# A change to a kernel

A Trainium2 kernel in raw Bass. Each change is traced through the code before it is run; then its result is given, and at the end why.

## The inputs

From the reference program:

~~~python
D_MODEL = 1024
BATCH = 1
SEQ = 512
DEPTH = 2
GRID_W = 64
CTX_LEN = 256
N_EVEN = (DEPTH + 1) // 2
N_ODD = DEPTH // 2
N_MOD = 6
ATT_WIDTH = D_MODEL // 2
HY_WIDTH = D_MODEL - ATT_WIDTH
ATT_V_DIM = 128
ATT_HEADS = ATT_WIDTH // ATT_V_DIM
ATT_QK_DIM = ATT_V_DIM // 2
Q_COLS = ATT_HEADS * 2 * ATT_QK_DIM
K_COLS = ATT_HEADS * 2 * ATT_QK_DIM
V_COLS = ATT_HEADS * ATT_V_DIM
KV_START = Q_COLS
HY_START = Q_COLS + K_COLS + V_COLS
HY_COLS = 3 * HY_WIDTH
IN_COLS = HY_START + HY_COLS
Q_BLOCK = 128
ROPE_BASE = 10000.0
HY_POS_EMB = 33
HY_FILTER_HIDDEN = 64
HY_SHORT_CONV = 3
HY_DECAY_TARGET = 1e-2
HY_FAST_DECAY_PCT = 0.3
HY_SLOW_DECAY_PCT = 1.5
HY_FILTER_STD = 0.005
POOL_WINDOWS = (2, 4, 8, 16)
POOL_GROUPS = len(POOL_WINDOWS)
POOL_GROUP_DIM = D_MODEL // POOL_GROUPS
D_FF = 4 * D_MODEL
NORM_EPS = 1e-6
SUBLN_EPS = 1e-5
LRU_WIDTH = D_MODEL
LRU_BLOCKS = 8
LRU_BLOCK_W = LRU_WIDTH // LRU_BLOCKS
CONV_W = 4
LRU_C = 8.0
MLA_HEADS = 8
QK_NOPE = 128
QK_ROPE = 64
def setup_inputs(seed=0):
    out = dict(first_inputs(seed))
    for name, value in second_inputs(seed + 1).items():
        if name != "x":
            out[name + "_2"] = value
    return out
def setup_inputs(seed=0):
    import zlib
    import numpy as np
    out = dict(_drawn_inputs(seed))
    spreads = {}
    factors = {'norm1_g': 3.292,
     'mix_b_out': 6.543,
     'lam_q1': 7.462,
     'lam_k1': 3.005,
     'lam_q2': 8.0,
     'lam_k2': 6.724,
     'subln_g': 5.003,
     'hy_conv_b': 8.0,
     'hy_pos_b1': 8.0,
     'hy_freq1': 8.0,
     'hy_pos_b2': 7.807,
     'hy_freq2': 8.0,
     'pool_scale': 4.847,
     'conv_b_2': 4.994,
     'lru_ba_2': 47.095,
     'lru_bx_2': 21.934,
     'q_norm_g_2': 8.0,
     'kv_norm_g_2': 8.0,
     'final_norm_g_2': 26.456}
    for name, (base, spread) in spreads.items():
        noise = np.random.default_rng([zlib.crc32(name.encode()), seed]).standard_normal(out[name].shape)
        drawn = base * np.exp(spread * noise) if base else spread * noise
        out[name] = jnp.asarray(drawn.astype(out[name].dtype))
    for name, factor in factors.items():
        out[name] = (out[name] * factor).astype(out[name].dtype)
    return out
~~~

## The kernel

This version passes the check below. Parts that the changes do not touch are left out, as marked.

~~~python
import math
import numpy as np
import concourse.bass as bass
from concourse import mybir
D, T, C = 1024, 512, 256
P = 128
KD = D // P
FF = 4 * D
F2 = -(-8 * D // (3 * 256)) * 256
SLOT = 2048
RING = 3
ADA_COLS = 384
# ... lines 13 to 15 left out
MODS_N = 6 * D // P
LATE_AT = CTX_ADA_N * ADA_COLS // P
LATE_N = MODS_N - LATE_AT
HALF1 = FF // P // 2
HALF2 = F2 // P // 2
HEADS1, HEADS2 = 4, 8
KEYS1 = T + C
# ... lines 23 to 28 left out
def pool_cols(i):
    return slice(POOL_COLS * i, min(POOL_COLS * (i + 1), T))
# ... lines 31 to 67 left out
def make_stages():
    stages, slot, evac, staged, taken = [], 0, 0, 0, 0
    for i, s in enumerate(_STAGES):
        st = Stage(i, *s)
        st.slot0, st.evac0, st.staged0, st.taken0 = slot, evac, staged, taken
# ... lines 73 to 77 left out
    columns = [(0, LATE_AT + n, n) for n in range(LATE_N)]
    late = [(i, s) for i in range(4) for s in range(stages[i].slots)]
    for (i, s), count in zip(late, (1, 1, 3, 3, 5, 5, 3, 3, 3, 2, 1)):
# ... lines 81 to 83 left out
    for n, first in enumerate((5, 9, 18)):
        section = [(st, s) for st in stages[first:first + 4] for s in range(st.slots)][1:-1]
        for i, (st, s) in enumerate(section):
            at, to = (MODS_N * j // len(section) for j in (i, i + 1))
            st.ada[s] = [(n + 1, m, LATE_N + n * MODS_N + m) for m in range(at, to)]
    return stages
class Site:
    def __init__(self, index, st, shift, apart):
        self.index, self.st, self.g0 = index, st, st.slot0
# ... lines 93 to 96 left out
        self.sem = ctx.enter_context(nc.semaphore(name))
        self.step, self.raised, self.seen = step, 0, {}
    def next(self, me, n=1):
        self.seen[me.name] = self.seen.get(me.name, 0) + n
# ... lines 101 to 104 left out
        self.done = Signal(nc, ctx, f"{name}_done")
    def count(self, ins, sig):
        sig.raised += 1
        self.last = (sig, sig.raised)
        return ins
    def own(self):
        sig, n = self.last
        return sig.sem, n * sig.step
def build(nc, a, out):
# ... lines 114 to 118 left out
    with ctx:
        base0 = (nc.sbuf_base + 31) // 32 * 32
        total = (nc.sbuf_bytes_remaining - 64) // 4
        ctx.enter_context(nc.sbuf_tensor("slab", [P, total], f32))
        cursor = [base0]
        def place(name, shape, dt=f32, at=None):
            size = 4 * int(np.prod(shape[1:]))
            where = cursor[0] if at is None else at
            if at is None:
                cursor[0] += (size + 31) // 32 * 32
                assert cursor[0] <= base0 + 4 * total, (name, cursor[0])
            return nc.alloc_sbuf_tensor_at(name, list(shape), dt, offset=where)
# ... lines 131 to 136 left out
        xz_at = cursor[0]
        xz = place("x_mod", [P, KD, T])
        xl = place("x_lo", [P, KD, T], f32r, at=xz_at)
        pool_x = place("pool_x", [P, KD, T], at=first_at)
        pool_w = place("pool_w", [P, 4, T], at=xz_at + 4 * 4 * T)
        pool_acc = place("pool_acc", [P, 2, T], at=xz_at)
# ... lines 143 to 151 left out
        big = place("big", [P, 32, T])
# ... lines 153 to 184 left out
        ch = place("ctx_hi", [P, KD, C], f32r, at=small_at)
        cz = place("ctx_mod", [P, KD, C], at=small_at + 4 * KD * C)
        cl = place("ctx_lo", [P, KD, C], f32r, at=small_at + 4 * KD * C)
# ... lines 188 to 193 left out
        ps = ctx.enter_context(nc.psum_tensor("psum", [P, 8, T], f32))
        def B(i, n=T):
            return ps[:, i, 0:n]
# ... lines 197 to 199 left out
        def S(name, step=1):
            if name not in signals:
                signals[name] = Signal(nc, ctx, name, step)
            return signals[name]
        def L(name):
            return S(name, 16)
        w_loaded = [L("w_loaded%d" % r) for r in range(RING)]
        w_hi_ready, w_split = S("w_hi_ready"), S("w_split")
        slots = [(st, s) for st in stages for s in range(st.slots)]
        taken, hid_hi_ready = S("taken"), S("hid_hi_ready")
        slot_done = S("slot_done")
        evacuated = S("evacuated")
        staging_used = S("staging_used")
        x_ready = S("x_ready")
        ada_loaded = [L("ada_loaded0"), L("ada_loaded1"), L("ada_loaded2")]
        ada_third = big[:, 26:28, :].rearrange("p a t -> p (a t)")
        def ada_place(n):
            if n < LATE_N:
                b, nth = n % 3, n // 3 + 1
            else:
                b, nth = n % 2, LATE_N // 3 + (n - LATE_N) // 2 + 1
            return ada_third if b == 2 else ada_w[:, b, :], ada_loaded[b], nth
        first_rows = first_home[:, :, :]
        first_loaded = [L("first_loaded%d" % b) for b in range(ADA_DEEP)]
        first_w = big[:, 4:28, :].rearrange("p a t -> p (a t)").rearrange("p (b h n) -> p b h n", b=ADA_DEEP, h=2)
        ada_used, ada_cols, ada_read = S("ada_used"), S("ada_cols"), S("ada_read")
        mixed, mlp1, mlp2 = stages[0:5], stages[5:9], stages[9:13]
        apart = (0, 1, mixed[4].slot0, mixed[4].slot0 + 1)
        hybrid = [stages[13:22], stages[22:31]]
        sites = [Site(n, *x) for n, x in enumerate((
            (mlp1[0], (0, 24), True), (mlp2[0], (1, 24), False),
            (hybrid[0][0], (0, 0), False), (hybrid[0][5], (0, 24), True),
            (hybrid[1][0], (1, 0), False), (hybrid[1][5], (1, 24), True)))]
        site_of = {x.g0: x for x in sites}
        merged = sites[2]
        x_used, scaled = S("x_used"), S("scaled")
        part_squared, part_hi = S("part_squared"), S("part_hi")
        sum_added = S("sum_added")
        alone = {0: (hid_h[:, 8:16, :], hid_l[:, 8:16, :])}
        alone[3] = alone[5] = (hid_l[:, 0:8, :], hid_l[:, 8:16, :])
        def unscaled(site):
            return alone[site.index] if site.apart else (xh, xl)
        first_sum, first_root = staging[:, 0, :], small[:, 4, :]
        engines = {n: Engine(nc, ctx, n) for n in ("sync", "scalar", "tensor", "vector", "gpsimd")}
        KT1 = big[:, 4:10, :].rearrange("p a t -> p (a t)").rearrange("p (h n) -> p h n", h=HEADS1)
        def four(x):
            return x.rearrange("p a t -> p (a t)").rearrange("p (t n) -> p t n", t=4)
        QK2 = ([small[:, 0, :], small[:, 1, :], small[:, 2, :], small[:, 3, :], rstd[:]],
               [big[:, 19 + n, :] for n in range(5)])
        V2 = (four(staging), four(big[:, 28:30, :]))
        first_norms = {T: (t1[:], rstd[:]), C: (big[:, 31, 0:C], staging[:, 0, 0:C])}
        tanh_of = [big[:, 16 + n, :] for n in range(4)]
        gate_in = [big[:, 20 + n, :] for n in range(4)]
        decay_of = [big[:, 28 + n, :] for n in range(4)]
        gate_of = (big[:, 16, :], big[:, 17, :])
        GATE_PARTS = 4
        GATE_STEP = 3 * KD // GATE_PARTS
        head_h = place("head_hi", [P, HEADS2, T], f32r, at=big_at)
        head_l = place("head_lo", [P, HEADS2, T], f32r, at=big_at + 4 * HEADS2 * T)
        rope_keys = (big[:, 27, :], big[:, 18, :])
        latent2 = staging[:, 1, :]
        exp_rows = (big[:, 30, :], big[:, 31, :], sq[:, 0, :])
        steps2 = 4 * HEADS2
        def proj_bank(pair, o):
            return 7 if pair == 0 and o % 2 else 0
        w_q = extra[:, 4:6, :].rearrange("p a t -> p (a t)")[:, 0:768].rearrange("p (k n) -> p k n", k=2)
# ... lines 266 to 271 stand in the diff
            return e.rearrange("p a t -> p (a t)")[:, 0:KEYS1]
        other1 = extra[:, 3:6, :].rearrange("p a t -> p (a t)")[:, 0:KEYS1]
        ring_in = [raw[:, r, :].rearrange("p (a t) -> p a t", a=4) for r in range(RING)]
        decay, dft_in, dft_back = ring_in
        u_cols, u_spec = ring_f[:, 0], (ring_f[:, 1], ring_f[:, 2])
        taps_diff = xz[:, 4:8, :]
        hidden1, hidden2 = big[:, 27, 0:256], big[:, 31, 0:256]
        filter_w = staging
        k_spec = ([small[:, 6, :], small[:, 7, :], staging[:, 0, :], staging[:, 1, :]], [big[:, 27 + f, :] for f in range(4)])
        uses1 = [("angle", 0), ("u", 0, 0, 0), ("u", 0, 0, 1), ("u", 0, 1, 0), ("angle", 1), ("u", 0, 1, 1)]
        uses1 += [("u", 1, f, odd) for f in range(2) for odd in range(2)]
        uses1 += [("tap", t, half) for t in range(4) for half in range(2)]
        uses1 += [("k", part, f, odd) for f in range(2) for part in range(2) for odd in range(2)]
        odd_parts = {("u", part, f): big[:, 28 + f, :] for part in range(2) for f in range(2)}
        odd_parts.update({("k", part, f): ring_f[:, 0, 2 * f + part] for part in range(2) for f in range(2)})
        BEHIND = {9: [("sums", 0, 0)], 10: [("sums", 1, 0)], 11: [("product", 0, 0), ("sums", 0, 1)],
                  12: [("product", 0, 1), ("sums", 1, 1)], 13: [("times", 0), ("product", 1, 0)], 14: [("product", 1, 1)],
                  15: [("times", 1)]}
        fill_at = {}
        def fill_of(n):
            return uses1[2 * n:2 * n + 2] if 2 * n < len(uses1) else (None, None)
        for n, (hd, q) in enumerate(steps1):
            for name in (*fill_of(n), ("osum", hd - 1) if hd and q == 1 else None):
                if name:
                    fill_at[name] = len(fill_at) + 1
        fill_at["osum", HEADS1 - 1] = len(fill_at) + 1
        pool_band = small[:, 0:5, :].rearrange("p a t -> p (a t)")[:, 0:len(POOL) * POOL_N * POOL_COLS]
        pool_band = pool_band.rearrange("p (g i n) -> p g i n", g=len(POOL), i=POOL_N)
        pool_z = big[:, 16:26, :].rearrange("p a t -> p (a t)").rearrange("p (i n) -> p i n", i=POOL_N)
        pool_banks = ((1, 3, 4), (0, 2, 7))
        pool_shift = big[:, 26:28, :].rearrange("p a t -> p (a t)")
        pool_roots = cols[:, 16:16 + POOL_N]
        block = ctx.enter_context(nc.Block())
        @block.sync
        def _(eng):
            me = engines["sync"]
            me.e = eng
            def load(dst, src, sig):
                me.count(eng.dma_start(dst, src).then_inc(L(sig).sem, 16), L(sig))
            def load_first_ada(n):
                b = n % ADA_DEEP
                if n >= ADA_DEEP:
                    eng.wait_ge(ada_cols.sem, n - ADA_DEEP + 1)
                for half in range(2):
                    eng.dma_start(first_w[:, b, half, :], a["ada_first"][2 * n + half]).then_inc(first_loaded[b].sem, 16)
            def load_slot(st, s):
                g = st.slot0 + s
                if g >= RING:
                    eng.wait_ge(slot_done.sem, g - RING + 1)
                eng.dma_start(raw[:, g % RING, 0:st.floats], a["w%d" % st.index][s]).then_inc(w_loaded[g % RING].sem, 16)
            def load_stage(st, first=0):
                for s in range(first, st.slots):
                    load_slot(st, s)
            load(vec[:], a["vec"], "vec_loaded")
            load_first_ada(0)
            for half in range(2):
                k4 = slice(4 * half, 4 * half + 4)
                load(h[:, k4, :], a["xT"].rearrange("(k p) t -> p k t", p=P)[:, k4, :], "x_loaded%d" % half)
            load(big[:, 0:4, :].rearrange("p a (b t) -> p (a b) t", t=C),
# ... lines 331 to 333 left out
            load_slot(mixed[0], 0)
            for n in range(ADA_DEEP, CTX_ADA_N):
                load_first_ada(n)
            load_slot(mixed[0], 1)
# ... lines 338 to 340 left out
            load_slot(mixed[1], 0)
            load(ident[:], a["ident"], "ident_loaded")
            load(causal[:], a["causal"], "causal_loaded")
            load_stage(mixed[1], 1)
            load_stage(mixed[2])
            hy, out1 = mixed[3], mixed[4]
# ... lines 347 to 351 left out
            eng.wait_ge(slot_done.sem, hy.slot0 + 4)
            load(decay, a["decay"].rearrange("(k p) t -> p k t", p=P), "decay_loaded")
            eng.wait_ge(slot_done.sem, hy.slot0 + 5)
            load(dft_in, a["dft_in"].rearrange("(k p) f -> p k f", p=P), "dft_loaded")
            eng.wait_ge(slot_done.sem, hy.slot0 + 6)
            load(dft_back, a["dft_back"].rearrange("k p t -> p k t"), "dft_back_loaded")
            eng.wait_ge(staging_used.sem, out1.staged0)
# ... lines 359 to 366 left out
            load_stage(out1, 2)
            load_slot(mlp1[0], 0)
            load_slot(mlp1[0], 1)
            load_slot(mlp1[0], 2)
            load_slot(mlp1[0], 3)
            load(small[:, 4, :].bitcast(i32), a["pos2"], "pos2_loaded")
            load_stage(mlp1[0], 4)
            load_stage(mlp1[1])
            eng.wait_ge(S("angles2").sem, 1)
            load(small[:, 0:5, :].rearrange("p a t -> p (a t)")[:, 0:len(POOL) * POOL_N * POOL_COLS], a["pool_band"], "pool_loaded")
            load_stage(mlp1[2])
            for s in range(4):
                load_slot(mlp1[3], s)
            load(pool_w[:], a["pool_w"].rearrange("p (a n) -> p a n", a=4), "pool_w_loaded")
            load_stage(mlp1[3], 4)
            load_slot(mlp2[0], 0)
            load_slot(mlp2[0], 1)
            eng.wait_ge(slot_done.sem, stages[9].slot0)
            eng.wait_ge(ada_read.sem, LATE_N + MODS_N)
            load(cond_row[:], a["c2_row"], "row_loaded")
            for st in mlp2:
                load_stage(st, 2 if st is mlp2[0] else 0)
            for l in range(2):
                load_slot(hybrid[l][0], 0)
                load_slot(hybrid[l][0], 1)
                load_slot(hybrid[l][0], 2)
                load(small[:, 0:4, :], a["lru_w"][l].rearrange("p (a n) -> p a n", a=4), "lru_loaded")
                load_stage(hybrid[l][0], 3)
                load_stage(hybrid[l][1])
                load_stage(hybrid[l][2])
                gate, out2 = hybrid[l][3], hybrid[l][4]
                def load_pair(pair):
                    if pair:
                        eng.wait_ge(S("proj_out").sem, 9 * (4 * l + pair))
                    load(w_q, a["w_uq"][l, pair].rearrange("k p n -> p k n"), "proj_loaded")
                    load(w_k, a["w_ukv"][l, pair, :, 0:256], "proj_loaded")
                    load(w_v, a["w_ukv"][l, pair, :, 256:512], "proj_loaded")
                load_slot(gate, 0)
                load_slot(gate, 1)
                load_pair(0)
                load_slot(gate, 2)
                load_pair(1)
                load_slot(gate, 3)
                load_pair(2)
                load_slot(out2, 0)
                load_pair(3)
                load_slot(out2, 1)
                load_stage(out2, 2)
                if l == 0:
                    eng.wait_ge(S("values2").sem, HEADS2)
                    load(cond_row[:], a["c2_row"], "row_loaded")
                for st in hybrid[l][5:]:
                    load_stage(st)
            for k in range(KD):
                eng.wait_ge(S("out_ready").sem, k + 1)
                load(out[k * P:(k + 1) * P, :], h[:, k, :], "stored")
            eng.wait_ge(L("stored").sem, 16 * (KD))
        @block.gpsimd
        def _(eng):
# ... lines 426 to 437 stand in the diff
                                eng.wait_ge(ada_read.sem, n - 2 if n < LATE_N else n - 1)
                            place_of_n, loaded, _ = ada_place(n)
                            eng.dma_start(place_of_n, a["ada%d" % layer][m - LATE_AT if layer == 0 else m]).then_inc(loaded.sem, 16)
            def mirrored(part, f):
                eng.wait_ge(S("fill_read").sem, fill_at["u", part, f, 1])
                plus, minus = (u_spec[part][:, 2 * f + i, :] for i in range(2))
                odd = odd_parts["u", part, f]
                me.count(g.tensor_tensor(plus, minus, odd, ALU.add).then_inc(me.done.sem, 1), me.done)
                eng.wait_ge(*me.own())
# ... lines 447 to 452 stand in the diff
            def lru_inputs(l):
                for t in range(KD):
                    eng.wait_ge(S("m_ready").sem, KD * l + t + 1)
                    b = extra[:, t % 4, :]
                    me.count(g.tensor_tensor(b, b, big[:, t, :], ALU.mult).then_inc(S("input_scaled").sem, 1), S("input_scaled"))
            load_columns(stages[5:13])
            lru_inputs(0)
            load_columns(stages[13:])
            lru_inputs(1)
        @block.tensor
        def _(eng):
            me = engines["tensor"]
            me.e = eng
            mm = nc.tensor.matmul
            def banks_free(g):
                st, s = slots[g]
                if g in site_of:
                    eng.wait_ge(scaled.sem, 2 * site_of[g].index + 2)
                elif st.takes:
                    eng.wait_ge(taken.sem, st.taken0 + (s + 1) * st.takes)
                else:
                    eng.wait_ge(evacuated.sem, st.evac0 + (s + 1) * st.outs)
            def three(o, w_h, w_l, x_h, x_l, first, last):
                mm(o, w_h, x_h, start=first, stop=False)
                mm(o, w_h, x_l, start=False, stop=False)
                return mm(o, w_l, x_h, start=False, stop=last)
            def slot(st, s, x_h, x_l, wait_k=None, x_read=None, order=None):
                g = st.slot0 + s
                r, b = g % 2, g % RING
                eng.wait_ge(w_split.sem, g + 1)
                if g >= 2:
                    banks_free(g - 2)
                if st.name == "v":
                    for o in range(KEYS1 // P):
                        dst = ps[:, 2 * r + (0, 1, 4)[o // 2], (o % 2) * 256:(o % 2) * 256 + 256]
                        for k in range(st.kt):
                            w = slice(k * 256, k * 256 + 256)
                            t = slice(o * P, o * P + P) if o < 4 else slice((o - 4) * P, (o - 3) * P)
                            t_h, t_l = (x_h[:, k, t], x_l[:, k, t]) if o < 4 else (ch[:, k, t], cl[:, k, t])
                            ins = three(dst, t_h, t_l, wh[:, b, w], wl[:, b, w], k == 0, k == st.kt - 1)
                else:
                    order = order or range(st.kt)
                    for k in order:
                        if wait_k:
                            wait_k(k)
                        for m in range(st.mt):
                            w = slice((k * st.mt + m) * P, (k * st.mt + m + 1) * P)
                            ends = (k == order[0], k == order[-1])
                            ins = three(B(2 * r + m), wh[:, b, w], wl[:, b, w], x_h[:, k, :], x_l[:, k, :], *ends)
                            if st.name == "k":
                                ins = three(B(4 + 2 * r + m, C), wh[:, b, w], wl[:, b, w], ch[:, k, :], cl[:, k, :], *ends)
                        if x_read and k < st.kt - 1:
                            ins.then_inc(x_read.sem, 1)
                ins.then_inc(slot_done.sem, 1)
            def next_k(k):
                eng.wait_ge(x_ready.sem, x_ready.next(me))
            def first_ada(n):
                eng.wait_ge(first_loaded[n % ADA_DEEP].sem, 32 * (n // ADA_DEEP + 1))
                for kk in range(KD):
                    q, at = 32 * (kk % 4), kk % 4 * ADA_COLS
                    ins = mm(ps[q:q + 2, n, 0:ADA_COLS], sc2[:, kk, :], first_w[:, n % ADA_DEEP, kk // 4, at:at + ADA_COLS],
                             start=kk < 4, stop=kk >= 4, tile_position=(0, q))
                ins.then_inc(ada_cols.sem, 1)
            def turn(n):
                eng.wait_ge(ada_used.sem, n + 1)
                for t in range(3):
                    ins = mm(ps[:, 6, 8 + 6 * n + 2 * t:10 + 6 * n + 2 * t], first_rows[:, n, t * P:(t + 1) * P],
                             V("group_sum", 0, 2), start=True, stop=True)
                return ins
            def row_sums(site=None):
                eng.wait_ge(sum_added.sem, sum_added.next(me, 2 * (KD - 1) if site is merged else KD - 1))
                if site is merged:
                    mm(B(6), ones[:], t1[:], start=True, stop=False)
                    mm(B(6), eps_ones[:], first_sum, start=False, stop=True)
                    ins = mm(B(5), ones[:], first_sum, start=True, stop=True)
                else:
                    ins = mm(B(6), ones[:], t1[:], start=True, stop=True)
                me.count(ins.then_inc(S("ssq_ready").sem, 1), S("ssq_ready"))
            def shift_columns(site):
                eng.wait_ge(S("shift_summed").sem, site.index + 1)
                for o in range(2):
                    ins = mm(ps[:, 4, o:o + 1], shift_acc[:, o * P:(o + 1) * P], ones[:, 0:1], start=True, stop=True)
                ins.then_inc(S("shift_cols").sem, 1)
            def products(st, x_h, x_l, first_waits=True):
                site = site_of.get(st.slot0)
                for s in range(st.slots):
                    if site and s == 0:
                        def next_part(k):
                            if k == 3:
                                row_sums(site)
                            next_k(k)
                        shift_columns(site)
                        slot(st, s, *unscaled(site), next_part, x_used)
                    else:
                        slot(st, s, x_h, x_l, next_k if s == bool(site) and first_waits else None,
                             order=(0, 1, 2, 4, 3, 5, 6, 7) if s == 0 and st is mixed[4] else None)
            def mlp(section):
                for n, st in enumerate(section):
                    if st.kt == KD:
                        products(st, xh, xl, first_waits=n == 0)
                    else:
                        products(st, hid_h, hid_l)
            def first_sum_of(n):
                eng.wait_ge(S("sq_summed").sem, 1 if n == T else 2)
                mm(B(6 if n == T else 7, n), ones[:], first_norms[n][0], start=True, stop=True).then_inc(S("first_summed").sem, 1)
            eng.wait_ge(S("consts_ready").sem, S("consts_ready").next(me))
            me.count(mm(ps[:, 6, 0:2], ones[0:64, :], lamp[0:64, :], start=True, stop=True).then_inc(S("lam_sums").sem, 1), S("lam_sums"))
            eng.wait_ge(S("silu_ready").sem, S("silu_ready").next(me))
            first_ada(0)
            first_sum_of(T)
            first_ada(1)
            first_sum_of(C)
            turn(0)
            for n in range(2, CTX_ADA_N):
                first_ada(n)
                turn(n - 1)
            me.count(turn(CTX_ADA_N - 1).then_inc(S("ada_turned").sem, 1), S("ada_turned"))
            products(mixed[0], xh, xl)
            products(mixed[1], xh, xl)
            products(mixed[2], xh, xl, False)
# ... lines 573 to 584 stand in the diff
                eng.wait_ge(S("head1").sem, hd)
                for j in range(KEYS1 // P):
                    ins = mm(B(6), big[:, 10 + j, hd * P:(hd + 1) * P], small[:, j, :], start=j == 0, stop=j == 5)
                me.count(ins.then_inc(S("values1").sem, 1), S("values1"))
            def osum1():
                eng.wait_ge(S("osq1").sem, S("osq1").next(me))
                fill_free()
                filled(mm(B(7), ones[:], sq[:, 0, :], start=True, stop=True))
            def fill_free():
                eng.wait_ge(S("fill_read").sem, S("fill_out").raised)
            def filled(ins):
                me.count(ins.then_inc(S("fill_out").sem, 1), S("fill_out"))
            def turn_u(j):
                parts = big[:, 20 + j, :].rearrange("p (i two) -> p two i", two=2)
                for t in range(4):
                    ins = nc.tensor.transpose(ps[:, 4 + j, t * P:(t + 1) * P], parts[:, t // 2, t % 2 * P:(t % 2 + 1) * P], ident[:])
                me.count(ins.then_inc(S("u_turns").sem, 1), S("u_turns"))
            def filter_layer(n):
                fill_free()
                if n == 0:
                    eng.wait_ge(L("filter_loaded").sem, L("filter_loaded").next(me, 4))
                    for r in range(2):
                        ins = mm(ps[64 * r:64 * r + 64, 7, 0:256], small[0:33, 6, 0:64], small[0:33, 7, r * 256:(r + 1) * 256],
                                 start=True, stop=True, tile_position=(0, 64 * r))
                else:
                    eng.wait_ge(S("sines").sem, 1)
                    for r in range(2):
                        rows = slice(64 * r, 64 * r + 64)
                        ins = mm(ps[rows, 7, 0:256], small[rows, 6, 64:128], hidden1[rows, :],
                                 start=True, stop=True, tile_position=(64 * r, 64 * r))
                filled(ins)
            def taps(t, half):
                fill_free()
                if t == 0 and half == 0:
                    eng.wait_ge(L("filter_w_loaded").sem, L("filter_w_loaded").next(me, 2))
                    eng.wait_ge(S("sines").sem, 2)
                rows = slice(64 * (t // 2), 64 * (t // 2) + 64)
                filled(mm(B(7), hidden2[rows, t % 2 * P:(t % 2 + 1) * P], filter_w[rows, half, :], start=True, stop=True))
            def spectrum(of, part, f, odd):
                fill_free()
                if of == "u":
                    if (part, f, odd) == (0, 0, 0):
                        eng.wait_ge(L("dft_loaded").sem, L("dft_loaded").next(me))
                    src = u_cols
                else:
                    eng.wait_ge(S("taps_used").sem, 4)
                    src = taps_diff if part else taps_sum
                at = 256 * part + f * P
                for t in (2 * odd, 2 * odd + 1):
                    ins = mm(B(7), dft_in[:, t, at:at + P], src[:, t, :], start=t % 2 == 0, stop=t % 2 == 1)
                filled(ins)
            def fill(use):
                if use is None:
                    return
                if use[0] == "angle":
                    filter_layer(use[1])
                elif use[0] == "tap":
                    taps(use[1], use[2])
                else:
                    spectrum(*use)
            def back(j):
# ... lines 646 to 650 left out
                for odd in range(2):
                    at = slice(256 * odd, 256 * odd + 256)
                    for i in range(4):
                        f, part = i // 2, i % 2
                        ins = mm(ps[:, 2 + j, at], k_spec[part][2 * f + odd][:, j * P:(j + 1) * P], dft_back[:, i, at],
                                 start=i == 0, stop=i == 3)
                me.count(ins.then_inc(S("conv_out").sem, 1), S("conv_out"))
            eng.wait_ge(staging_used.sem, mixed[3].staged0)
            eng.wait_ge(evacuated.sem, mixed[4].evac0)
            scores1(0)
# ... lines 661 to 663 left out
            for n, (hd, q) in enumerate(steps1):
                if n + 1 < len(steps1):
                    scores1(n + 1, (0,))
# ... lines 667 to 669 left out
                if n + 1 < len(steps1):
                    scores1(n + 1, (1,))
# ... lines 672 to 675 left out
                for j in range(KEYS1 // P):
                    ins = nc.tensor.transpose(ps[:, 4 + j // 4, (j % 4) * P:(j % 4 + 1) * P],
# ... lines 678 to 682 left out
            values1(HEADS1 - 1)
# ... lines 684 to 687 left out
            products(mixed[4], xh, xl)
# ... lines 689 to 692 left out
            for j in range(2):
                mm(B(5 + j), ones[:], pool_acc[:, j, :], start=True, stop=True).then_inc(S("pool_shift_out").sem, 1)
            def pool_mix(g):
# ... lines 696 to 698 left out
                for i in range(POOL_N):
                    for k in range(2):
                        ins = mm(ps[:, pool_banks[g % 2][i // 2], i % 2 * 256:i % 2 * 256 + 256],
# ... lines 702 to 705 left out
            def pool_sums():
                eng.wait_ge(sum_added.sem, sum_added.next(me, KD - 1))
                eng.wait_ge(S("pool_shift_read").sem, 2)
                for i in range(POOL_N):
                    ins = mm(ps[:, 5, i:i + 1], t1[:, pool_from(i):pool_from(i) + P], ones[:, 0:1], start=True, stop=True)
                me.count(ins.then_inc(S("ssq_ready").sem, 1), S("ssq_ready"))
            def pool_window(n):
# ... lines 713 to 715 left out
                for i in range(POOL_N):
                    to = pool_cols(i)
                    ins = mm(ps[:, 5 + n % 2, to], pool_z[:, i, n * P:(n + 1) * P], pool_band[:, g, i, 0:to.stop - to.start],
# ... lines 719 to 728 left out
            for l in range(2):
# ... lines 730 to 732 left out
                for n, (st, s) in enumerate(gates):
                    if n < KD // 2:
                        for t in (2 * n, 2 * n + 1):
# ... lines 736 to 739 left out
                            mm(B(bank), LRU_W[:, t, :], big[:, t, :], start=True, stop=True)
                            mm(B(bank + 1), LRU_W[:, 8 + t, :], big[:, t, :], start=True, stop=True).then_inc(S("gates_out").sem, 1)
                    if n == KD // 2:
                        eng.wait_ge(S("gates_read").sem, KD * (l + 1))
                        eng.wait_ge(S("latents_squared").sem, l + 1)
                        for k in range(2):
                            mm(B(4), ones[:], sq[:, k, :], start=k == 0, stop=k == 1)
                        mm(B(5), ones[:], latent2, start=True, stop=True).then_inc(S("latents_summed").sem, 1)
# ... lines 748 to 751 left out
                def proj2(pair, o):
# ... lines 753 to 758 left out
                    if o < 3:
                        for k in range(2):
                            ins = mm(B(bank), w_q[:, k, o * P:(o + 1) * P], big[:, 24 + k, :],
                                     start=k == 0, stop=k == 1)
                    elif o < 5:
                        ins = mm(B(bank), w_k[:, (o - 3) * P:(o - 2) * P], big[:, 26, :], start=True, stop=True)
                    else:
                        t = o - 5
                        ins = mm(B(bank, 256), big[:, 26, t * P:(t + 1) * P], w_v, start=True, stop=True)
                    me.count(ins.then_inc(S("proj_out").sem, 1), S("proj_out"))
                def scores2(i):
# ... lines 770 to 777 left out
                    mm(dst, qk[hd][:, q * P:keys], qk[3 + hd][:, 0:keys], start=True, stop=False)
                    mm(dst, qk[2][:, q * P:keys], rope_keys[hd][:, 0:keys], start=False, stop=False)
                    mm(ps[:, 2 + n % 3, q * P:keys], ident_b, causal_b, start=False, stop=True).then_inc(S("scores2").sem, 1)
                def values2(hd):
# ... lines 782 to 786 left out
                    for j in range(4):
                        ins = mm(ps[:, 7, j * P:T], v2[:, j, hd % 2 * P:(hd % 2 + 1) * P], extra[:, j, j * P:T],
                                 start=j == 0, stop=j == 3)
                    ins.then_inc(S("values2").sem, 1)
                def gate_part(n):
                    m, part = n // GATE_PARTS, n % GATE_PARTS
                    g, o = hybrid[l][3].slot0 + m // 2, m % 2
# ... lines 794 to 797 left out
                    for i in range(GATE_STEP * part, GATE_STEP * (part + 1)):
                        k, which = i // 3, i % 3
                        w = slice((2 * k + o) * P, (2 * k + o + 1) * P)
                        ins = mm(B(1), (wl if which == 2 else wh)[:, g % RING, w], (xl if which == 1 else xh)[:, k, :],
                                 start=i == 0, stop=i == 3 * KD - 1)
                    if part == GATE_PARTS - 1:
                        ins.then_inc(slot_done.sem if o else S("gate_half").sem, 1)
# ... lines 805 to 809 left out
                for i in range(steps2):
# ... lines 811 to 824 left out
                    for j in range(q + 1):
                        ins = nc.tensor.transpose(ps[:, 5 + n % 2, j * P:(j + 1) * P],
# ... lines 827 to 834 left out
        def _(eng):
# ... lines 836 to 848 left out
            def row_copy(n):
                eng.wait_ge(ada_cols.sem, n + 1)
                act(first_rows[:, n, :], ps[:, n, 0:ADA_COLS], ACT.Copy).then_inc(ada_used.sem, 1)
# ... lines 852 to 886 left out
            def scaled_his(site):
# ... lines 888 to 890 left out
                for k in range(KD):
                    eng.wait_ge(S("y_ready").sem, S("y_ready").next(me))
                    if site.apart:
                        eng.wait_ge(slot_done.sem, site.g0)
                    elif k < KD - 1:
                        eng.wait_ge(x_used.sem, (KD - 1) * site.index + k + 1)
                    else:
                        eng.wait_ge(slot_done.sem, site.g0 + 1)
# ... lines 899 to 906 left out
            def split_ahead(st, s):
                g = st.slot0 + s + 2
                if g < len(slots) and g not in apart and g - 2 not in site_of:
                    split_hi(g)
            def evacuate(st, s, fn):
                g = st.slot0 + s
                split_ahead(st, s)
                if g not in site_of:
                    eng.wait_ge(slot_done.sem, g + 1)
                for o in range(st.outs):
                    q = st.staged0 + s * st.outs + o
                    if st.staged and q >= 2:
                        eng.wait_ge(staging_used.sem, q - 1)
# ... lines 920 to 932 left out
            def mlp(section, site=None):
                for st in section:
                    if st is section[-1]:
                        ready_root()
                    for s in range(st.slots):
                        g, r = st.slot0 + s, (st.slot0 + s) % 2
# ... lines 939 to 943 left out
                        elif st.name == "up":
                            if g not in site_of:
                                eng.wait_ge(slot_done.sem, g + 1)
                            for o in range(2):
                                q = st.staged0 + 2 * s + o
                                eng.wait_ge(staging_used.sem, q - 1)
# ... lines 950 to 956 left out
                        elif st.name == "gateup":
                            if g in site_of:
                                ins = act(staging[:, s % 2, :], sq[:, 0, :], ACT.Silu, bias=shift_out[:, 0:1])
                            else:
                                eng.wait_ge(slot_done.sem, g + 1)
# ... lines 962 to 974 left out
            me.count(act(lame, ps[:, 6, 0:2], ACT.Exp).then_inc(S("lam_exp").sem, 1), S("lam_exp"))
            eng.wait_ge(*me.own())
            ctx_in = big[:, 0:4, :].rearrange("p a (b t) -> p (a b) t", t=C)
            first_squares([h[:, k, :] for k in range(KD)], T, 0, {0: "x_loaded0", 4: "x_loaded1"})
            first_squares([ctx_in[:, k, :] for k in range(KD)], C, KD - 1, {0: "ctx_loaded"})
            first_scale(T, 6, 1)
            row_copy(0)
            first_scale(C, 7, 2)
# ... lines 983 to 992 left out
            stage(mixed[0], lambda s, o, r, dst: act(dst, B(2 * r + o), ident_f, bias=q_bias[:, 2 * s + o:2 * s + o + 1],
                                                     scale=64 ** -0.5))
            stage(mixed[1], lambda s, o, r, dst: act(
                dst[:, 0:T if o < 2 else C], B(2 * r + o) if o < 2 else B(4 + 2 * r + o - 2, C), ident_f,
                bias=V("mix_b_in", 4 + 2 * s + o % 2)))
            stage(mixed[2], lambda s, o, r, dst: act(
                dst[:, 0:256], ps[:, 2 * r + (0, 1, 4)[o // 2], (o % 2) * 256:(o % 2) * 256 + 256], ACT.Copy))
            stage(mixed[3], lambda s, o, r, dst: act(dst, B(2 * r + o), ident_f, bias=V("mix_b_in", 12 + 2 * s + o)))
            def exps1(n, use=None):
                for c in range(2):
# ... lines 1003 to 1011 left out
                    me.count(act(dst, ps[:, 2 * c:2 * c + 2, :].rearrange("p a t -> p (a t)")[:, 0:KEYS1],
# ... lines 1013 to 1022 left out
                me.count(act(rstd[:], B(7), ACT.Sqrt, bias=eps5, scale=1.0 / P).then_inc(S("fill_read").sem, 1), S("fill_read"))
                eng.wait_ge(S("fill_read").sem, fill_at["osum", hd])
# ... lines 1025 to 1041 left out
                act(dst, B(7), ACT.Copy).then_inc(S("fill_read").sem, 1)
                eng.wait_ge(S("fill_read").sem, fill_at[use])
# ... lines 1044 to 1050 left out
            for n, (hd, q) in enumerate(steps1):
# ... lines 1052 to 1056 left out
                me.count(act(small[:, 0:6, q * P:(q + 1) * P],
                                        ps[:, 4:6, :].rearrange("p a t -> p (a t)")[:, 0:KEYS1].rearrange("p (j t) -> p j t", t=P),
# ... lines 1059 to 1067 left out
                if n == len(steps1) - 2:
                    eng.wait_ge(S("filter_sums").sem, 4)
                    split_hi(mixed[4].slot0)
            osq1(HEADS1 - 1)
            oroot1(HEADS1 - 1)
            eng.wait_ge(S("product_ready").sem, 2)
            split_hi(mixed[4].slot0 + 1)
# ... lines 1075 to 1077 left out
            for s in range(mixed[4].slots):
                evacuate(mixed[4], s, lambda s, o, r, dst: act(dst, B(2 * r + o), ident_f, bias=bias_out[:, 2 * s + o:2 * s + o + 1]))
                for m in (2 * s, 2 * s + 1):
                    eng.wait_ge(staging_used.sem, mixed[4].staged0 + m + 1)
# ... lines 1082 to 1089 left out
            me.count(act(pool_roots, ps[:, 5, 0:POOL_N], ACT.Sqrt, bias=eps6, scale=1.0 / D).then_inc(S("root_ready").sem, 1), S("root_ready"))
# ... lines 1091 to 1095 left out
            for l in range(2):
# ... lines 1097 to 1114 left out
                def latent_squares():
                    eng.wait_ge(evacuated.sem, hybrid[l][2].evac0)
                    eng.wait_ge(staging_used.sem, hybrid[l][0].staged0 + KD)
# ... lines 1118 to 1152 left out
                def gate_take(m):
                    g = hybrid[l][3].slot0 + m // 2
                    if m % 2:
                        eng.wait_ge(slot_done.sem, g + 1)
# ... lines 1157 to 1172 left out
                for i in range(steps2):
# ... lines 1174 to 1181 left out
                    if i % 8 == 2:
                        split_hi(hybrid[l][3].slot0 + 2 + i // 8)
# ... lines 1184 to 1200 left out
        def _(eng):
# ... lines 1202 to 1278 left out
            def scale_tiles(site):
# ... lines 1280 to 1282 left out
                me.count(v.tensor_copy(shift_out[:], ps[:, 4, 0:2]).then_inc(me.done.sem, 1), me.done)
                eng.wait_ge(*me.own())
                split_lo(site.g0 + 2)
                eng.wait_ge(slot_done.sem, site.g0 + 1)
# ... lines 1287 to 1329 left out
            def split_ahead(st, s):
                g = st.slot0 + s + 2
# ... lines 1332 to 1335 left out
            def staged(st, s, o, fn):
                if o == 0:
                    split_ahead(st, s)
                q = st.staged0 + s * st.outs + o
                eng.wait_ge(evacuated.sem, st.evac0 + s * st.outs + o + 1)
                fn(staging[:, q % 2, :], q)
                eng.wait_ge(staging_used.sem, q + 1)
            def used(ins, q, wait=False):
                ins.then_inc(staging_used.sem, 1)
                me.last = (staging_used, q + 1)
                if wait:
                    eng.wait_ge(staging_used.sem, q + 1)
# ... lines 1348 to 1378 left out
            def mlp(section, gate, next_gain, site=None):
                buf, col = gate
                for st in section:
                    if st is section[-1]:
                        next_gain()
                    for s in range(st.slots):
                        g, r = st.slot0 + s, (st.slot0 + s) % 2
                        split_ahead(st, s)
                        if st.name == "up":
                            for o in range(2):
                                q, k = st.staged0 + 2 * s + o, 2 * s + o
# ... lines 1390 to 1406 left out
                        else:
                            eng.wait_ge(slot_done.sem, g + 1)
# ... lines 1409 to 1435 left out
            def add_out2(st, l, site):
                for s in range(st.slots):
                    g, r = st.slot0 + s, (st.slot0 + s) % 2
# ... lines 1439 to 1444 left out
                    eng.wait_ge(slot_done.sem, g + 1)
# ... lines 1446 to 1463 left out
            me.count(v.memset(ps[:, 0:CTX_ADA_N, 0:ADA_COLS], 0.0).then_inc(me.done.sem, 1), me.done)
# ... lines 1465 to 1531 left out
            ctx_in = big[:, 0:4, :].rearrange("p a (b t) -> p (a b) t", t=C)
            x_mod, ctx_mod = [xz[:, k, :] for k in range(KD)], [cz[:, k, :] for k in range(KD)]
            summed(KD, T)
            summed(KD, C)
            normed(h_tiles, T, x_mod)
            normed([ctx_in[:, k, :] for k in range(KD)], C, ctx_mod)
            split_lo(0)
            eng.wait_ge(S("ada_turned").sem, S("ada_turned").next(me))
            turned = ps[:, 6, 8:8 + 6 * CTX_ADA_N].rearrange("p (m b) -> p m b", b=2)
# ... lines 1541 to 1552 left out
            for s in range(2):
                for o in range(2):
                    staged(mixed[0], s, o, lambda x, q: used(rope(big[:, 2 * s + o, :], x, big[:, 28, :], big[:, 29, :]), q))
                modulation(mixed[0], s)
            for s in range(2):
                for o in range(4):
                    hd = 2 * s + o % 2
                    if o < 2:
                        staged(mixed[1], s, o, lambda x, q: used(rope(KT1[:, hd, 0:T], x, big[:, 28, :], big[:, 29, :]), q))
                    else:
                        staged(mixed[1], s, o, lambda x, q: used(v.tensor_copy(KT1[:, hd, T:KEYS1], x[:, 0:C]), q))
                modulation(mixed[1], s)
            for s in range(2):
                for o in range(6):
                    c = slice(s * 256, s * 256 + 256)
                    staged(mixed[2], s, o, lambda x, q: used(
                        v.tensor_tensor(big[:, 10 + o, c], x[:, 0:256], big[:, 30, c], ALU.add), q))
                modulation(mixed[2], s)
            def max1(n, parts=(0, 1)):
                for c in parts:
                    at = 2 * (n % 2) + c
                    eng.wait_ge(S("scores1").sem, S("scores1").next(me))
                    me.count(v.reduce_max(negmax[:, at:at + 1], ps[:, 2 * c:2 * c + 2, :].rearrange("p a t -> p (a t)")[:, 0:KEYS1], AX,
                                          negate=True).then_inc(S("negmax1").sem, 1), S("negmax1"))
                    eng.wait_ge(*me.own())
            for s in range(6):
                for o in range(2):
# ... lines 1580 to 1593 left out
                    staged(mixed[3], s, o, conv)
                modulation(mixed[3], s)
# ... lines 1596 to 1620 left out
                                ALU.mult, ALU.add).then_inc(S("fill_read").sem, 1)
                eng.wait_ge(S("fill_read").sem, fill_at["angle", n])
# ... lines 1623 to 1629 left out
                v.tensor_tensor(to, B(7), decay[:, t, :], ALU.mult).then_inc(S("fill_read").sem, 1)
                eng.wait_ge(S("fill_read").sem, fill_at["tap", t, half])
# ... lines 1632 to 1639 left out
                eng.wait_ge(S("fill_read").sem, fill_at["k", part, f, 1])
# ... lines 1641 to 1693 left out
            split_lo(mixed[4].slot0)
# ... lines 1695 to 1706 left out
            head1(HEADS1 - 1)
            for j in range(1, 4):
                long_conv(j)
            split_lo(mixed[4].slot0 + 1)
            eng.wait_ge(ada_read.sem, LATE_N)
# ... lines 1712 to 1719 left out
            add_out(mixed[4], (0, 16), sites[0])
            scale_tiles(sites[0])
            def pool_gains():
                eng.wait_ge(ada_read.sem, LATE_N + 16)
                gains(gain[:, :], mods[:, 1, 8:16], V("norm1_g1", 0, 8))
            mlp(mlp1, (0, 40), pool_gains)
            eng.wait_ge(ada_read.sem, LATE_N + MODS_N)
# ... lines 1727 to 1734 left out
            def pool_turn(g):
                for i in range(POOL_N):
                    eng.wait_ge(S("pool_mixed").sem, 3 * g + i // 2 + 1)
                    at = slice(i % 2 * 256, i % 2 * 256 + 256)
                    me.count(v.scalar_tensor_tensor(pool_z[:, i, g * 256:(g + 1) * 256], ps[:, pool_banks[g % 2][i // 2], at],
# ... lines 1740 to 1754 left out
            def merged_gains():
                eng.wait_ge(ada_read.sem, LATE_N + MODS_N + 16)
# ... lines 1757 to 1760 left out
            for l in range(2):
                eng.wait_ge(ada_read.sem, LATE_N + (2 + l) * MODS_N)
# ... lines 1763 to 1857 left out
                for i in range(steps2):
# ... lines 1859 to 1867 left out
                    if i % 8 == 2:
                        split_lo(hybrid[l][3].slot0 + 2 + i // 8)
# ... lines 1870 to 1878 left out
                def lru_gains():
                    eng.wait_ge(ada_read.sem, LATE_N + 2 * MODS_N + 16)
# ... lines 1881 to 1895 left out
def layouts(i):
# ... lines 1897 to 1935 left out
    for n in range(2):
        w1, w2 = i["mlp_w1"][n], i["mlp_w2"][n]
        for half in range(2):
            r = slice(half * FF // 2, (half + 1) * FF // 2)
# ... lines 1940 to 1946 left out
        both = np.stack([gate.reshape(D, F2 // P, P), up.reshape(D, F2 // P, P)], 2).reshape(D, 2 * F2)
# ... lines 1948 to 1988 left out
        .reshape(2, P, 384) for q in range(4)]) for n in range(2)]))
# ... lines 1990 to 2005 left out
~~~

## The check

Each version is built for the chip and then run in the instruction-level simulator with its race detector on. The run must end, and the outputs must be finite and agree with the reference within bounds. A version can fail by a data race, a semaphore race, a deadlock, NaN or inf, wrong values, a read of memory that it has not written, or a refusal by the build. The simulator fills memory that was never written with NaN and refuses most reads of bytes that still belong to an earlier tile.

## Change 1, to the kernel above

~~~diff
--- before.py
+++ after.py
@@ -266,6 +266,7 @@
         w_k, w_v = extra[:, 5, 256:512], shift_acc[:, :]
         ahead = {2: (0, 1), 3: (2, None), 4: (3, 4), 5: (5, None), 6: (6, 7), 7: (8, None)}
         LRU_W = small[:, 0:4, :].rearrange("p a t -> p (a t)").rearrange("p (g n) -> p g n", g=16)
+        q_second = [big[:, 30, :]] + [place("q_second%d" % hd, [P, T], at=xz_at + 4 * hd * T)[:] for hd in range(1, HEADS1)]
         steps1 = [(hd, q) for hd in range(HEADS1) for q in range(T // P)]
         def rows1(n):
             e = big[:, 24:27, :] if n % 2 == 0 else extra[:, 0:3, :]
@@ -426,12 +427,25 @@
             me = engines["gpsimd"]
             me.e = eng
             g = nc.gpsimd
+            def pad_queries(hd):
+                if hd == 0:
+                    eng.wait_ge(staging_used.sem, mixed[3].staged0)
+                else:
+                    eng.wait_ge(slot_done.sem, mixed[4].slot0)
+                second = q_second[hd]
+                me.count(g.tensor_copy(second[64:128], big[64:128, hd, :]).then_inc(me.done.sem, 1), me.done)
+                me.count(g.memset(second[0:64], 0.0).then_inc(me.done.sem, 1), me.done)
+                eng.wait_ge(*me.own())
+                me.count(g.memset(big[64:128, hd, :], 0.0).then_inc(S("q_padded").sem, 1), S("q_padded"))
+                eng.wait_ge(*me.own())
             def load_columns(stages):
                 for st in stages:
                     for s in range(st.slots):
                         for layer, m, n in st.ada.get(s, ()):
                             if n in (0, LATE_N):
                                 eng.wait_ge(S("row_made").sem, 1 if n == 0 else 2)
+                            if n == LATE_N - 8:
+                                pad_queries(0)
                             if n == LATE_N + 2 * MODS_N:
                                 eng.wait_ge(S("values2").sem, HEADS2)
                             if n >= 3:
@@ -447,6 +461,8 @@
                 me.count(g.tensor_tensor(minus, minus, odd, ALU.subtract).then_inc(S("mirrored").sem, 1), S("mirrored"))
                 eng.wait_ge(*me.own())
             load_columns(mixed)
+            for hd in range(1, HEADS1):
+                pad_queries(hd)
             for part in range(2):
                 for f in range(2):
                     mirrored(part, f)
@@ -573,12 +589,14 @@
             products(mixed[3], xh, xl, False)
             def scores1(n, parts=(0, 1)):
                 hd, q = steps1[n]
+                if q == 0 and 0 in parts:
+                    eng.wait_ge(S("q_padded").sem, hd + 1)
                 for c in parts:
                     eng.wait_ge(S("exp1").sem, max(0, 2 * (n - 1) + c + 1))
-                    r = slice(64 * c, 64 * c + 64)
-                    mm(ps[:, 2 * c, :], big[r, hd, q * P:(q + 1) * P], KT1[r, hd, 0:T], start=True, stop=True)
-                    me.count(mm(ps[:, 2 * c + 1, 0:C], big[r, hd, q * P:(q + 1) * P],
-                                           KT1[r, hd, T:KEYS1], start=True, stop=True).then_inc(S("scores1").sem, 1), S("scores1"))
+                    queries = (q_second[hd] if c else big[:, hd, :])[:, q * P:(q + 1) * P]
+                    mm(ps[:, 2 * c, :], queries, KT1[:, hd, 0:T], start=True, stop=True)
+                    me.count(mm(ps[:, 2 * c + 1, 0:C], queries, KT1[:, hd, T:KEYS1],
+                                start=True, stop=True).then_inc(S("scores1").sem, 1), S("scores1"))
             eng.wait_ge(L("ident_loaded").sem, L("ident_loaded").next(me))
             def values1(hd):
                 eng.wait_ge(S("turned1").sem, 4 * hd + 4)
~~~

### Trace

1. The hunks, in order.
 - Hunk 1 adds `q_second`: entry 0 is `big[:, 30, :]`. Entries 1 to 3 are new [128, 512] f32 names at `xz_at + 4 * hd * T`, that is xz (x_mod/x_lo) tiles 1, 2 and 3.
 - Hunk 2 adds `pad_queries(hd)` on gpsimd: a copy, two memsets, the new semaphore `q_padded`, and waits on `staging_used` or `slot_done`. It is called for head 0 at `n == LATE_N - 8`.
 - Hunk 3 calls it for heads 1 to 3 after `load_columns(mixed)`, before `mirrored`.
 - Hunk 4 changes `scores1`: it waits on `q_padded` and uses 128-row operands in place of 64-row slices of `big` and `KT1`. PSUM banks 0 to 3 are unchanged.

2. Placement and legality. T is 512, so 4 * hd * T is hd * 2048 bytes, exactly one [P, T] f32 tile. Names 1 to 3 cover bytes 2048 to 8191 of xz, and xz is 16384 bytes per partition. `place` with `at` does not move the cursor, so no space is added. The gpsimd operands are SBUF f32 on partitions 64:128 to 64:128 and 0:64, with no PSUM. The matmul operands are f32 against f32 KT1, 128 stationary columns, N = 512 and 256, each within one bank. Legal.

3. Does `n == LATE_N - 8` ever occur inside `load_columns(mixed)`? The counts 1, 1, 3, 3, 5, 5, 3, 3, 3, 2, 1 sum to 30. MODS_N is 48, so LATE_N = 30 gives LATE_AT = 18 and CTX_ADA_N = 6. The trigger is n = 22. The vector loops give mixed[0..3] slot counts 2, 2, 2, 6. Columns 0, 1 fall in mixed[0], 2 to 7 in mixed[1], 8 to 17 in mixed[2], and 18 to 20 then 21 to 23 in the first two slots of mixed[3]. So n = 22 is met once, in mixed[3] slot 1. Later calls have n above 22, so `pad_queries(0)` does not repeat.

4. Can the new wait at n = 22 deadlock? It is `eng.wait_ge(staging_used.sem, mixed[3].staged0)`. Vector reaches that count at the end of mixed[2], after `modulation(mixed[2], s)` has consumed at most column 17. Columns 0 to 21 are already issued when gpsimd stops here. Nothing before the end of mixed[2] needs column 22. The wait is met.

5. Pad for head 0, by hand. `tensor_copy(second[64:128], big[64:128, 0, :])` raises `me.done` to d+1 and `memset(second[0:64], 0.0)` to d+2; the two write disjoint partitions. `eng.wait_ge(*me.own())` waits for d+2, which needs both. The Trainium skill (GPSIMD engine) warns that consecutive Pool instructions are no barrier between cores; here the wait stands before `memset(big[64:128, hd, :], 0.0)`, so the copy has read its source. That memset raises `q_padded` to 1, and `own()` waits on it. For hd = 3 it raises 4.

6. Are the bytes of `big[:, 0, :]` written by then? The rope in mixed[0] is passed to `used(..., q)`, which raises `staging_used`; the threshold mixed[3].staged0 covers every earlier q. The same count covers the last printed readers of big tile 30, the mixed[2] additions `big[:, 30, c]`, each passed to `used`. For heads 1 to 3 gpsimd has already taken this wait in program order.

7. Tiles 1 to 3 of xz: does TensorE still read xl there? `eng.wait_ge(slot_done.sem, mixed[4].slot0)` is count 12, reached when all slots 0 to 11 have finished; each `slot` puts its increment on its last matmul. TensorE matmuls complete in program order per the Trainium skill (TensorE), so the xl reads of mixed[0] to mixed[3] are over. The earlier x_mod writers feed those matmuls and lie behind the same chain.

8. Does that wait hang? TensorE runs mixed[3] before `scores1(0)`. Its slots need `w_split` and evacuations, not `q_padded`. Gpsimd has issued all thirty columns by then, so vector's modulations proceed. Count 12 arrives. The pads for heads 1 to 3 run before `mirrored`, which needs fills; they do not need fills themselves. No cycle.

9. The tensor wait. `if q == 0 and 0 in parts` waits hd + 1. Trips: n = 0 waits 1, with both parts under it; n = 4 (hd 1) waits 2 in the call with parts (0,), and the call with parts (1,) follows on the same queue; n = 12 waits 4. `q_padded` has one raiser, in order, so no foreign increment can satisfy it.

10. Values. For c = 0 the stationary operand is `big[:, hd, ...]` with rows 64:128 zero, so the sum is rows 0:64 of Q against K. For c = 1 it is `q_second[hd]` with rows 0:64 zero, so rows 64:128. KT1 is written on all 128 partitions by rope (0:T) and by the context copy (T:KEYS1); finite rows times zero give zero. Both matmuls start with `start=True`. The `scores1` count stays one per part, and `exp1` waits are unchanged.

11. Does another writer overrun big tile 30 while head 0 reads it? `k_spec[1][3]` is `big[:, 30]`. `uses1` has 6 + 4 + 8 + 8 = 26 entries, k entries at indices 18 to 25, two per step, so n = 9 to 12. Head 0 reads tile 30 for n = 0 to 3, and `scores1(3)` is issued in trip 2. The k spectra follow on the TensorE queue, and their consumers follow `fill_out`. `odd_parts` uses 28 and 29, `hidden1` 27, `hidden2` 31, `rows1` 24:27, `ada_third` 26:28. `exp_rows` belongs to the later hybrid. No printed clash. The scratch in `conv` and in the sine step is left out.

12. Does anything write xz tiles 1 to 3 while heads 1 to 3 still need them? `taps_diff` is xz 4:8, disjoint. `pool_acc` and `pool_w` come after mixed[4]. mixed[4] reads xl, so the attention outputs go there; the body of `head1` is left out. An output at its own tile hd would fit: tile hd is dead once scores of head hd are done, and head 0's query does not use xz tile 0. `taps_sum` is defined in a left-out line, as is the exact tile that `head1` writes. Neither can be settled further.

13. Other readers of `big[64:128, hd]` after zeroing: in the printed code only `scores1` reads tiles 0 to 3 until the later aliases are rewritten. The zeroing touches nothing else.

14. Weighing. Ordering, counts, values and legality close on printed lines. The riskiest new access is the gpsimd write into xz tiles 1 to 3, closed against earlier xl reads by `slot_done >= mixed[4].slot0`; second is big tile 30, closed by `staging_used >= mixed[3].staged0`. The residual risk is unseen scratch, which would appear as a race. The forecast is a pass.

Verdict before the run: it passes the check (chance of passing: 76 in 100).

### Result

The version passed the check. It also gave the right result on a Trainium2 chip.

## Why change 1 passed

A near version failed with a data race:

~~~text
RaceCondition: Serialization hazard (Pool instruction with Q7 core 0 writing SBUF partitions 64-79 then Pool instruction with Q7 core 4 writing SBUF partitions 64-79): the earlier instruction is Pool instruction #46 and engine Pool is only synchronized with Pool instructions through #45 when the current instruction issues; two Q7 cores both reading, or both writing, the same 16 SBUF partitions at the same time can corrupt data and hang the Pool engine (seen on trn2 hardware). Make the Pool engine wait for the earlier instruction's completion before it issues the current one.
Earlier instruction:
[cut]
~~~

From that version to this one:

~~~diff
--- before.py
+++ after.py
@@ -438,4 +438,5 @@
                 eng.wait_ge(*me.own())
                 me.count(g.memset(big[64:128, hd, :], 0.0).then_inc(S("q_padded").sem, 1), S("q_padded"))
+                eng.wait_ge(*me.own())
             def load_columns(stages):
                 for st in stages:
~~~

The easiest place to break is the hand-over from `pad_queries` to the next Pool instruction. Its last write is `g.memset(big[64:128, hd, :], 0.0)`, on an operand that starts at partition 64, so core 0 writes 64-79. The tensor ops in `mirrored` span all partitions from 0, so there core 4 writes 64-79.

The deciding rule comes from the near version's message: two Q7 cores must not both write the same 16 partitions at once, and Pool must wait for the earlier instruction's completion. The GPSIMD page agrees that consecutive Pool instructions are no barrier.

The final `eng.wait_ge(*me.own())` supplies that completion, since `me.last` then names `q_padded`. It is the only line the near version lacks. Its message says Pool was synchronized through #45 but not #46, with core 0 and then core 4. The pair is likely head 3's last memset and the first `mirrored` op: the next pad's copy also starts at 64, and its 0:64 memset reaches only partitions 0-63. The `fill_read` wait in `mirrored` does not order that memset.

The other new orders hold by `slot_done >= mixed[4].slot0` for the xz tiles, `staging_used >= mixed[3].staged0` for the queries, and `q_padded >= hd + 1` for the scores. The near version's chip run: not run.

The trace in hindsight. The forecast was right. Step 5 came nearest to deciding it: it cites the Pool no-barrier warning and mentions the trailing `own()` wait. It tests only the pair inside one pad, though; no step asks what that wait protects afterwards, the change of start partition from 64 to 0 before `mirrored`. Step 14 ranks the xz write first instead.

The counts recompute: 30 late columns, n = 22 in the second slot of mixed[3], threshold 12, 26 `uses1` entries with the k entries in steps 9 to 12. Steps 11 and 12 left open the scratch in `conv`, `taps_sum` and the tile written by `head1`; the pass shows that the checker finds no clash there. The right result on the chip is one run of this version.

To carry over. When Pool work on a partition slice is added ahead of Pool work on another start partition, count the Q7 cores from each operand's start and check that a completion wait stands between the last instruction of one and the first of the other.
